# A change to a kernel

A Trainium2 kernel in raw Bass. Each change is traced through the code before it is run; then its result is given, and at the end why.

## The inputs

From the reference program:

~~~python
D_MODEL = 1024
BATCH = 1
SEQ = 256
DEPTH = 1
D_RNN = 1024
RG_BLOCKS = 4
RG_BW = D_RNN // RG_BLOCKS
CONV_W = 4
RG_C = 8.0
N_HEADS = 16
N_KV = 4
HEAD_DIM = 64
HPG = N_HEADS // N_KV
CMP_LEN = 32
CMP_STRIDE = 16
CMP_HID = 256
SEL_LEN = 64
SEL_TOPN = 16
WINDOW = 512
Q_BLK = 64
D_FF = -(-8 * D_MODEL // (3 * 256)) * 256
EPS = 1e-6
FORCE_SCORE = 1e6
Q_W = N_HEADS * HEAD_DIM
KV_W = N_KV * HEAD_DIM
IN_SPLITS = (D_RNN, D_RNN, Q_W, KV_W, KV_W, KV_W, KV_W, KV_W, KV_W, 3 * N_HEADS, 2 * D_MODEL)
D_IN = sum(IN_SPLITS)
kernel_name = "hawk_nsa_parallel_gated_hybrid"
_drawn_inputs = setup_inputs
def setup_inputs(seed: int = 0) -> dict:
    key = jax.random.key(seed)
    ks = jax.random.split(key, 32)
    f32 = jnp.float32
    L = DEPTH
    def nrm(k, shape, fan_in):
        return jax.random.normal(k, shape, f32) * (fan_in ** -0.5)
    a0 = jax.random.uniform(ks[8], (L, D_RNN), f32, 0.9, 0.999)
    return {
        "x": jax.random.normal(ks[0], (BATCH, SEQ, D_MODEL), f32),
        "norm1": 1.0 + 0.02 * jax.random.normal(ks[1], (L, D_MODEL), f32),
        "w_in": nrm(ks[2], (L, D_MODEL, D_IN), D_MODEL),
        "conv_w": nrm(ks[3], (L, CONV_W, D_RNN), CONV_W),
        "conv_b": 0.01 * jax.random.normal(ks[4], (L, D_RNN), f32),
        "rg_wa": nrm(ks[5], (L, RG_BLOCKS, RG_BW, RG_BW), RG_BW),
        "rg_ba": 0.01 * jax.random.normal(ks[6], (L, D_RNN), f32),
        "rg_wi": nrm(ks[7], (L, RG_BLOCKS, RG_BW, RG_BW), RG_BW),
        "rg_bi": 0.01 * jax.random.normal(ks[9], (L, D_RNN), f32),
        "rg_lambda": jnp.log(a0) - jnp.log1p(-a0),
        "q_norm": 1.0 + 0.02 * jax.random.normal(ks[10], (L, HEAD_DIM), f32),
        "k_norm": 1.0 + 0.02 * jax.random.normal(ks[11], (L, 3, HEAD_DIM), f32),
        "cmp_pos_k": 0.02 * jax.random.normal(ks[12], (L, CMP_LEN, HEAD_DIM), f32),
        "cmp_pos_v": 0.02 * jax.random.normal(ks[13], (L, CMP_LEN, HEAD_DIM), f32),
        "cmp_k_w1": nrm(ks[14], (L, CMP_LEN * HEAD_DIM, CMP_HID), CMP_LEN * HEAD_DIM),
        "cmp_k_w2": nrm(ks[15], (L, CMP_HID, HEAD_DIM), CMP_HID),
        "cmp_v_w1": nrm(ks[16], (L, CMP_LEN * HEAD_DIM, CMP_HID), CMP_LEN * HEAD_DIM),
        "cmp_v_w2": nrm(ks[17], (L, CMP_HID, HEAD_DIM), CMP_HID),
        "w_rg_out": nrm(ks[18], (L, D_RNN, D_MODEL), D_RNN),
        "w_nsa_out": nrm(ks[19], (L, Q_W, D_MODEL), Q_W),
        "w_o": nrm(ks[20], (L, D_MODEL, D_MODEL), D_MODEL),
        "norm2": 1.0 + 0.02 * jax.random.normal(ks[21], (L, D_MODEL), f32),
        "w_gate": nrm(ks[22], (L, D_MODEL, D_FF), D_MODEL),
        "w_up": nrm(ks[23], (L, D_MODEL, D_FF), D_MODEL),
        "w_down": nrm(ks[24], (L, D_FF, D_MODEL), D_FF),
    }
def setup_inputs(seed=0):
    import zlib
    import numpy as np
    out = dict(_drawn_inputs(seed))
    spreads = {}
    factors = {'norm1': 6.776,
     'conv_b': 7.174,
     'rg_ba': 38.505,
     'rg_bi': 34.521,
     'q_norm': 8.0,
     'k_norm': 8.0,
     'cmp_pos_k': 41.208,
     'cmp_pos_v': 64.0,
     'norm2': 13.037}
    for name, (base, spread) in spreads.items():
        noise = np.random.default_rng([zlib.crc32(name.encode()), seed]).standard_normal(out[name].shape)
        drawn = base * np.exp(spread * noise) if base else spread * noise
        out[name] = __import__('jax').numpy.asarray(drawn.astype(out[name].dtype))
    for name, factor in factors.items():
        out[name] = (out[name] * factor).astype(out[name].dtype)
    return out
~~~

## The kernel

This version passes the check below. Parts that the changes do not touch are left out, as marked.

~~~python
from contextlib import ExitStack
import numpy as np
import concourse.bass as bass
from concourse import mybir
F32 = mybir.dt.float32
F32R = mybir.dt.float32r
ALU = mybir.AluOpType
ACT = mybir.ActivationFunctionType
AX = mybir.AxisListType.X
P = 128
S = 256
D = 1024
T2 = S // P
KC = D // P
HEADS, GROUPS, DH = 16, 4, 64
DFF = 2816
FF = DFF // P
CONV = 4
EPS = 1e-6
NEG = -float(2 ** 120)
SCALE = DH ** -0.5
SLOT = 2048
ORDER = [("rx", 4), ("kk", 2), ("rg", 2), ("kc", 1), ("vc", 1), ("qa", 2), ("w1k", 2), ("qb", 2), ("w1v", 2), ("vv", 2),
         ("ry", 4), ("rgo", 4), ("mg", 8), ("nso", 4), ("wo", 4), ("gu", FF), ("dn", FF // 2)]
FIRST = {}
NSLOT = 0
for _name, _n in ORDER:
    FIRST[_name] = NSLOT
    NSLOT += _n
ACC_ORDER = [("rx", 4), ("kk", 2), ("rg", 8), ("kc", 1), ("vc", 1), ("qa", 2), ("w1k", 1), ("qb", 2), ("w1v", 1),
             ("vv", 2), ("ry", 4), ("rgo", 4), ("mg", 8), ("nso", 4), ("wo", 4), ("gu", FF), ("dn", 4)]
USE = {}
_u = 0
for _name, _n in ACC_ORDER:
    USE[_name] = _u
    _u += _n
MISC_ORDER = [("xT", 4), ("ng", 1), ("ngT", 1), ("kT", 4), ("hidk", 1), ("qTa", 2), ("kcn", 1), ("kcT", 1),
              ("qTb", 2), ("hidv", 1), ("cmps", 2), ("vrep", 1), ("pcT", 1), ("att", 4 * HEADS), ("mT", 4), ("hT2", 4)]
MISC = {}
_u = 0
for _name, _n in MISC_ORDER:
    MISC[_name] = _u
    _u += _n
RAW = 3
HL = 3
AHEAD = HL - 1
RG_A = FIRST["rg"] + 3
RG_SQ = FIRST["rg"] + 7
RG_ROOT = RG_SQ + 1
RG_SCAN = (FIRST["rg"] + 9, FIRST["rg"] + 11)
SPLIT_LAST = {15, FIRST["rg"], FIRST["rg"] + 1, FIRST["nso"] + 3, FIRST["wo"], FIRST["wo"] + 3, FIRST["wo"] + 4, FIRST["dn"]}
HEAD0 = FIRST["ry"]
G1, G2, CW, CB, BA, BI, LAM, QN, KN, PK, PV, NPRM = 0, 8, 16, 48, 56, 64, 72, 80, 81, 84, 100, 116
NG_W, W2K, W2V, NSMALL = 0, 384, 512, 640
def hybrid_layer(nc, x, stream, small_w, params, out):
    ctx = ExitStack()
    with ctx:
        def sb(name, shape, dt=F32):
            return ctx.enter_context(nc.sbuf_tensor(name, shape, dt))
        def sem(name):
            return ctx.enter_context(nc.semaphore(name))
# ... lines 62 to 65 left out
        scr = sb("scr", [P, 6144])
        h_hi = sb("h_hi", [P, KC, S], F32R)
        h_lo = sb("h_lo", [P, KC, S], F32R)
# ... lines 69 to 71 left out
        vcx = sb("vcx", [P, 2, 8, DH])
        pcT = sb("pcT", [P, 2, S])
# ... lines 74 to 78 left out
        ident = sb("ident", [P, P])
# ... lines 80 to 82 left out
        bd = sb("bd", [P, 8])
# ... lines 84 to 87 left out
        gates = sb("gates", [P, T2, 3, HEADS])
        gtmp = sb("gtmp", [48, S])
        sm = sb("sm", [P, 13, 8])
        cst = sb("cst", [P, 4, 32])
        ast = sb("ast", [P, 5, 4])
        psum = [ctx.enter_context(nc.psum_tensor(f"bank{b}", [P, 512], F32)) for b in range(8)]
# ... lines 94 to 101 left out
        hid = [v_sb[0:64, 0, 256 * j:256 * (j + 1)] for j in range(2)]
        kcn = v_sb[0:64, 1, 0:P]
        kcsq = v_sb[0:64, 1, P:P + 64]
        cexp = scr[:, 2048:2560]
        A = scr[:, 0:2048].rearrange("p (m s) -> p m s", m=KC)
        B = scr[:, 2048:4096].rearrange("p (m s) -> p m s", m=KC)
        C = scr[:, 4096:6144].rearrange("p (m s) -> p m s", m=KC)
# ... lines 109 to 134 left out
        def f(ap):
            return ap.bitcast(F32)
        def acc(u):
            return psum[u % 4]
        def misc(m):
            return psum[4 + m % 4]
        o_bank = misc(MISC["att"] + 3)[:, S:2 * S]
        def misc_count(m):
            return m + 1 if m < MISC["att"] else m + 1 - 4 * HEADS
# ... lines 144 to 147 left out
        acc_free = [sem(f"acc_free{i}") for i in range(4)]
        misc_done = sem("misc_done")
        s_done, ta_done, tb_done = sem("s_done"), sem("ta_done"), sem("tb_done")
        misc_free = [sem(f"misc_free{i}") for i in range(4)]
# ... lines 152 to 160 left out
        hid_ready, hid_hi, hid_lo = sem("hid_ready"), sem("hid_hi"), sem("hid_lo")
        c_copied = sem("c_copied")
        kcn_ready, c_shift, c_exp, c_ready = sem("kcn_ready"), sem("c_shift"), sem("c_exp"), sem("c_ready")
# ... lines 164 to 172 left out
        ya_ready, g0_tanh, m_gated, g1_ready = sem("ya_ready"), sem("g0_tanh"), sem("m_gated"), sem("g1_ready")
        merged = sem("merged")
        x1_ready, silu_ready, a_prod, a_hi_ready, a_lo_ready = sem("x1_ready"), sem("silu_ready"), sem("a_prod"), sem("a_hi_ready"), sem("a_lo_ready")
        wo_half, u_ready = sem("wo_half"), sem("u_ready")
        dn_done, res_ready, stored = sem("dn_done"), sem("res_ready"), sem("stored")
        act_chain, dve_chain, pool_chain = sem("act_chain"), sem("dve_chain"), sem("pool_chain")
        def wait_acc_free(eng, u):
            if u >= 4:
                eng.wait_ge(acc_free[u % 4], u // 4)
        def wait_misc_free(eng, m):
            if m >= 4:
                eng.wait_ge(misc_free[m % 4], m // 4)
        def wait_misc_read(eng, m):
            eng.wait_ge(misc_free[m % 4], m // 4 + 1)
        NORM_X, NORM_K, NORM_Q0, NORM_Q1, NORM_KC, NORM_X1 = range(6)
        NORM_SHAPE = [(P, 2), (P, 16), (P, 16), (P, 16), (64, 1), (P, 2)]
        RS_BEFORE = [0, 1, 3, 5, 7, 8]
        def rs_count(n, t=0):
            return RS_BEFORE[n] + t + 1
        def rs_wide(n, t, shape):
            r = rs[:, n, 8 * t:8 * t + 8]
            for _ in range(len(shape) - 2):
                r = r.unsqueeze(len(r.shape))
            return r.broadcast_to(shape)
# ... lines 197 to 200 left out
            def load(i, r):
                sp.dma_start(raw[:, r, :], stream[bass.ds(i, 1), :, :].rearrange("o p n -> (o p) n")).then_inc(landed[r], 16)
# ... lines 203 to 238 left out
            def rsqrt(n, t=0, w=None):
                p = NORM_SHAPE[n][0]
                w = w or NORM_SHAPE[n][1]
                pool.wait_ge(ms_ready, rs_count(n, t))
                c = slice(w * t, w * t + w)
                pool.tensor_tensor(rs[0:p, n, c], ms[0:p, n, c], half[0:p, 0:w], ALU.pow).then_inc(rs_ready, 1)
# ... lines 245 to 274 left out
        def _(sc):
# ... lines 276 to 278 left out
            def split_hi(i):
                if i >= NSLOT:
                    return
                sc.wait_ge(landed[i % RAW], 16 * (i // RAW + 1))
                if i >= HL:
                    sc.wait_ge(slot_done, i - HL + 1)
                sc.activation(w_hi[:, i % HL, :], raw[:, i % RAW, :], ACT.Copy).then_inc(hi_ready, 1)
            def acc_ready(slot):
                sc.wait_ge(slot_done, slot + 1)
# ... lines 288 to 293 left out
            def unit_hi(m, j, gain_col):
                sc.wait_ge(misc_done, misc_count(m))
                for e in range(2):
                    c = 2 * j + e
                    ins = sc.activation(h_hi[:, c, :], misc(m)[:, e * S:(e + 1) * S], ACT.Copy,
                                        scale=prm[:, gain_col + c:gain_col + c + 1])
                ins.then_inc(evac_hi, 1)
# ... lines 301 to 306 left out
            def squares_and_copy(name, first_slot, use, dst, n, copied):
                acc_ready(first_slot + 1)
                if n > NORM_K:
                    sc.wait_ge(sq_summed, 2 * (n - NORM_K))
                for t in range(T2):
                    sc.activation(sq[:, t, :], acc(use + t)[:, :], ACT.Square).then_inc(squares, 1)
                for t in range(T2):
                    sc.activation(dst[:, t, :], acc(use + t)[:, :], ACT.Copy).then_inc(acc_free[(use + t) % 4], 1)
            for i in range(NSLOT + 2):
# ... lines 316 to 320 left out
                if 1 <= h <= HEADS:
                    m = MISC["att"] + 4 * (h - 1)
                    sc.wait_ge(ta_done, h)
                    if h >= 2:
                        sc.wait_ge(o_done, h - 1)
                    sc.activation(pTa, misc(m + 2)[:, :], ACT.Copy).then_inc(misc_free[(m + 2) % 4], 1)
                    sc.wait_ge(tb_done, h)
                    sc.activation(pTb, misc(m + 3)[:, 0:256], ACT.Copy).then_inc(misc_free[(m + 3) % 4], 1)
                for v in range(2):
                    if i == FIRST["ry"] + 3 + 2 * v:
                        u = USE["ry"] + 2 * v + 1
                        sc.wait_ge(acc_free[u % 4], u // 4 + 1)
                        sc.activation(B[:, 4 * v:4 * v + 4, :], B[:, 4 * v:4 * v + 4, :],
                                      ACT.Gelu_apprx_tanh).then_inc(gelu_ready, 1)
                if 0 <= h < HEADS:
# ... lines 336 to 339 left out
                    for j, (a, b) in enumerate(((0, 128), (128, 256), (256, 512), (512, 768))):
# ... lines 341 to 343 left out
                                            scale=SCALE, accum_out=ast[:, 2, j:j + 1])
                        if j % 2 == 1:
                            ins.then_inc(misc_free[(m + j // 2) % 4], 1)
                for v in range(2):
                    if i == FIRST["ry"] + 3 + 2 * v:
                        for n in (2 * v, 2 * v + 1):
                            sc.wait_ge(y_ready, n + 1)
# ... lines 351 to 379 left out
                for pnl, name in enumerate(("qa", "qb")):
                    if i == FIRST[name] + 2:
                        if pnl == 0:
                            sc.wait_ge(z_lo_ready, 2)
                        squares_and_copy("q", FIRST[name], USE[name],
                                         qz[:, :, pnl * 512:(pnl + 1) * 512], NORM_Q0 + pnl, q_copied)
                    if i == FIRST[name] + 5 - pnl:
                        for v in range(2):
                            m = MISC[("qTa", "qTb")[pnl]] + v
                            sc.wait_ge(misc_done, misc_count(m))
                            pr = 4 * pnl + 2 * v
                            for e in range(2):
# ... lines 392 to 409 left out
                if i == FIRST["w1k"] + 4:
                    sc.wait_ge(misc_done, misc_count(MISC["kcn"]))
                    sc.activation(kcsq, misc(MISC["kcn"])[0:64, 0:64], ACT.Square,
                                  accum_out=ss[0:64, NORM_KC, 0:1]).then_inc(squares, 1)
                if i == FIRST["w1k"] + 6:
                    sc.wait_ge(misc_done, misc_count(MISC["kcT"]))
                    sc.activation(kc_hh, misc(MISC["kcT"])[:, 0:64], ACT.Copy, scale=prm[:, KN:KN + 1]).then_inc(evac_hi, 1)
                if i == HEAD0 - 1:
                    sc.wait_ge(c_shift, 1)
                    sc.activation(cexp, cexp, ACT.Exp, scale=SCALE).then_inc(c_exp, 1)
                r = i - FIRST["rx"] - 2
                if 0 <= r < 4:
                    sc.wait_ge(xr_ready, r + 1)
# ... lines 423 to 458 left out
                if i == RG_ROOT:
                    sc.wait_ge(asq_used, 3)
                    sc.activation(Dr[:, :, :], Dr[:, :, :], ACT.Sqrt, scale=0.25).then_inc(root_ready, 1)
                r = i - FIRST["ry"] - 1
                if 0 <= r < 4:
                    acc_ready(FIRST["ry"] + r)
                    u = USE["ry"] + r
                    sc.activation(B[:, 2 * r:2 * r + 2, :], acc(u)[:, :].rearrange("p (m s) -> p m s", m=2),
                                  ACT.Copy).then_inc(acc_free[u % 4], 1)
                for pnl in range(2):
                    if i == FIRST["rgo"] + pnl + 3:
# ... lines 470 to 517 left out
        def _(ve):
            chain = [0]
            def link(ins):
                chain[0] += 1
                ins.then_inc(dve_chain, 1)
                ve.wait_ge(dve_chain, chain[0])
            def split_lo(i):
                if i >= NSLOT:
                    return
                ve.wait_ge(hi_ready, i + 1)
                ve.tensor_tensor(w_lo[:, i % HL, :], raw[:, i % RAW, :], f(w_hi[:, i % HL, :]),
                                 ALU.subtract).then_inc(lo_ready, 1)
            def mean(n, scale):
                p, w = NORM_SHAPE[n]
                ve.tensor_scalar(ms[0:p, n, 0:w], ss[0:p, n, 0:w], scale, EPS, ALU.mult, ALU.add).then_inc(ms_ready, 1)
# ... lines 533 to 564 left out
            def unit_lo(m, j, gain_col, count):
                ve.wait_ge(evac_hi, count)
                for e in range(2):
                    c = 2 * j + e
                    ins = ve.scalar_tensor_tensor(out=h_lo[:, c, :], in0=misc(m)[:, e * S:(e + 1) * S],
                                                  scalar=prm[:, gain_col + c:gain_col + c + 1],
                                                  in1=f(h_hi[:, c, :]), op0=ALU.mult, op1=ALU.subtract)
                ins.then_inc(misc_free[m % 4], 1)
# ... lines 573 to 580 left out
            def sums(n, count):
                for t in range(T2):
                    c = slice(8 * t, 8 * t + 8)
                    ve.wait_ge(squares, count + t + 1)
                    ve.tensor_reduce(ss[:, n, c], sq[:, t, :].rearrange("p (h d) -> p h d", d=DH), AX, ALU.add).then_inc(sq_summed, 1)
                    ve.wait_ge(sq_summed, 2 * (n - NORM_K) + t + 1)
                    ve.tensor_scalar(ms[:, n, c], ss[:, n, c], 1.0 / DH, EPS, ALU.mult, ALU.add).then_inc(ms_ready, 1)
            for i in range(NSLOT + 2):
                h = i - HEAD0
                if h >= 3 and h % 2 == 1 and h <= HEADS + 1:
                    pair = (h - 3) // 2
                    ve.wait_ge(o_hi, pair + 1)
                    ve.tensor_tensor(oT[:, pair, 1, :], o_bank, f(oT[:, pair, 0, :]),
                                     ALU.subtract).then_inc(o_ready, 1)
                if 0 <= h < HEADS:
                    m = MISC["att"] + 4 * h
                    for t in range(T2):
                        ve.wait_ge(s_done, 2 * h + t + 1)
# ... lines 599 to 616 left out
                for v in range(2):
                    if i == FIRST["ry"] + 3 + 2 * v:
                        for n in (2 * v, 2 * v + 1):
                            ve.wait_ge(y_hi_ready, n + 1)
                            ve.tensor_tensor(y_lo[:, 2 * n:2 * n + 2, :], A[:, 2 * n:2 * n + 2, :], f(y_hi[:, 2 * n:2 * n + 2, :]),
                                             ALU.subtract).then_inc(y_lo_ready, 1)
                if i == HEAD0:
                    m = MISC["pcT"]
                    ve.wait_ge(misc_done, misc_count(m))
                    ve.tensor_copy(pcT[:, :, :].rearrange("p a s -> p (a s)"), misc(m)[:, :]).then_inc(misc_free[m % 4], 1)
                if i not in SPLIT_LAST:
                    split_lo(i + AHEAD)
                if i == FIRST["kk"] + 3:
                    for t in range(T2):
                        ve.wait_ge(rs_ready, rs_count(NORM_K, t))
                        u = USE["kk"] + t
                        ve.wait_ge(acc_free[u % 4], u // 4 + 1)
                        ve.tensor_tensor(kn[:, t, :].rearrange("p (c e d) -> p c e d", c=8, e=2),
                                         kz[:, t, :].rearrange("p (c d) -> p c d", c=8).unsqueeze(2).broadcast_to([P, 8, 2, DH]),
# ... lines 636 to 679 left out
                if i == FIRST["kk"] + 4:
                    for g in range(GROUPS):
                        m = MISC["kT"] + g
                        ve.wait_ge(evac_hi, 4 + g + 1)
                        for b in range(2):
                            ins = ve.scalar_tensor_tensor(out=k_ll[:, g, b * S:(b + 1) * S], in0=misc(m)[:, b * S:(b + 1) * S],
                                                          scalar=prm[:, KN + 1 + b:KN + 2 + b],
                                                          in1=f(k_hh[:, g, b * S:(b + 1) * S]), op0=ALU.mult, op1=ALU.subtract)
                        ins.then_inc(misc_free[m % 4], 1)
                for pnl, name in enumerate(("qa", "qb")):
                    if i == FIRST[name] + 2:
                        sums(NORM_Q0 + pnl, 3 + 2 * pnl)
                    if i == FIRST[name] + 5 - pnl:
                        for v in range(2):
                            m = MISC[("qTa", "qTb")[pnl]] + v
                            pr = 4 * pnl + 2 * v
# ... lines 696 to 720 left out
                if i == FIRST["w1k"] + 5:
                    ve.wait_ge(rs_ready, rs_count(NORM_KC))
                    ve.tensor_scalar(kcn.rearrange("p (e d) -> p e d", e=2),
                                     misc(MISC["kcn"])[0:64, 0:64].unsqueeze(1).broadcast_to([64, 2, DH]),
                                     rs[0:64, NORM_KC, 0:1], None, ALU.mult).then_inc(misc_free[MISC["kcn"] % 4], 1)
                if i == FIRST["w1k"] + 6:
                    m = MISC["kcT"]
                    ve.wait_ge(evac_hi, 13)
                    ve.scalar_tensor_tensor(out=kc_ll, in0=misc(m)[:, 0:64], scalar=prm[:, KN:KN + 1], in1=f(kc_hh),
                                            op0=ALU.mult, op1=ALU.subtract).then_inc(misc_free[m % 4], 1)
                if i == HEAD0 - 1:
                    ex3 = cexp.rearrange("p (c n) -> p c n", n=16)
                    for t in range(T2):
                        m = MISC["cmps"] + t
                        ve.wait_ge(misc_done, misc_count(m))
                        ve.tensor_copy(cexp[:, t * S:(t + 1) * S], misc(m)[:, 0:S]).then_inc(c_copied, 1)
                    for t in range(T2):
                        m = MISC["cmps"] + t
                        ve.wait_ge(c_copied, t + 1)
                        ct = cexp[:, t * S:(t + 1) * S]
                        ve.tensor_tensor(ct, misc(m)[:, S:2 * S], ct, ALU.add).then_inc(misc_free[m % 4], 1)
                    wait_misc_read(ve, m)
                    link(ve.tensor_reduce(cst[:, 0, :], ex3, AX, ALU.max))
                    link(ve.tensor_scalar(cst[:, 1, :], cst[:, 0, :], -1e30, None, ALU.max))
                    ve.tensor_tensor(ex3, ex3, cst[:, 1, :].unsqueeze(2).broadcast_to([P, 32, 16]), ALU.subtract).then_inc(c_shift, 1)
                    ve.wait_ge(c_exp, 1)
                    link(ve.tensor_reduce(cst[:, 0, :], ex3, AX, ALU.add))
                    link(ve.tensor_scalar(cst[:, 2, :], cst[:, 0, :], 1e-30, None, ALU.max))
                    link(ve.reciprocal(cst[:, 3, :], cst[:, 2, :]))
                    link(ve.tensor_tensor(cst[:, 2, :].rearrange("p (t h) -> p t h", t=T2),
                                          cst[:, 3, :].rearrange("p (t h) -> p t h", t=T2), gates[:, :, 0, :], ALU.mult))
                    ve.tensor_tensor(ex3, ex3, cst[:, 2, :].unsqueeze(2).broadcast_to([P, 32, 16]), ALU.mult).then_inc(c_ready, 1)
                if i == HEAD0 - 1:
                    m = MISC["vrep"]
                    ve.wait_ge(misc_done, misc_count(m))
                    for hf in range(2):
                        ins = ve.tensor_tensor(vcx[:, hf, :, :], misc(m)[:, hf * DH:(hf + 1) * DH].unsqueeze(1).broadcast_to([P, 8, DH]),
                                               bd[:, :].unsqueeze(2).broadcast_to([P, 8, DH]), ALU.mult)
                    ins.then_inc(misc_free[m % 4], 1)
                r = i - FIRST["rx"] - 2
                if 0 <= r < 4:
                    ve.wait_ge(xr_hi, r + 1)
                    ve.tensor_tensor(y_lo[:, 2 * r:2 * r + 2, :], A[:, 2 * r:2 * r + 2, :], f(y_hi[:, 2 * r:2 * r + 2, :]),
                                     ALU.subtract).then_inc(xr_lo, 1)
                r = i - FIRST["rx"] - 1
                if 0 <= r < 4:
# ... lines 767 to 849 left out
                        ve.tensor_tensor(xs[:, t, 512:1024], acc(USE["wo"] + 2 + t)[:, :], xs[:, t, 512:1024], ALU.add).then_inc(x1_ready, 1)
# ... lines 851 to 882 left out
                    ve.tensor_tensor(xv, acc(USE["dn"] + 2 * t + n)[:, :], xv, ALU.add).then_inc(res_ready, 1)
        @block.tensor
        def _(pe):
            def three(out_, l_hi, l_lo, r_hi, r_lo, start, stop):
                pe.matmul(out_, l_hi, r_hi, start=start, stop=False)
                pe.matmul(out_, l_hi, r_lo, start=False, stop=False)
                return pe.matmul(out_, l_lo, r_hi, start=False, stop=stop)
            def slot_ready(i):
                pe.wait_ge(lo_ready, i + 1)
            def direct(i, u, a_h, a_l, units=None):
                slot_ready(i)
                wait_acc_free(pe, u)
                s = i % HL
                for mt in range(2):
                    for k in range(KC):
                        if units is not None and mt == 0 and k % 2 == 0:
                            wait_misc_read(pe, units + k // 2)
                        c = k * 256 + mt * P
                        ins = three(acc(u)[:, mt * S:(mt + 1) * S], w_hi[:, s, c:c + P], w_lo[:, s, c:c + P],
                                    a_h[:, k, :], a_l[:, k, :], k == 0, k == KC - 1)
                ins.then_inc(slot_done, 1)
# ... lines 904 to 919 left out
            def h_of(t_):
                return lambda k, t: t_[:, k, t * P:(t + 1) * P]
            def o_of(e):
                return lambda k, t: oT[:, k, e, t * P:(t + 1) * P]
            def transposed_unit(m, src, j):
                wait_misc_free(pe, m)
                for e in range(2):
                    for t in range(T2):
                        c = 2 * j + e
                        ins = pe.transpose(misc(m)[:, e * S + t * P:e * S + (t + 1) * P], src[:, t, c * P:(c + 1) * P], ident[:, :])
                ins.then_inc(misc_done, 1)
            def merged_transposed(v):
                pe.wait_ge(merged, 2 * v + 2)
                for j in (2 * v, 2 * v + 1):
                    transposed_unit(MISC["mT"] + j, mrg, j)
            pe.wait_ge(consts, 4)
            def keep_busy(n):
                for _ in range(n):
                    pe.transpose(psum[3][:, 0:P], ident[:, :], ident[:, :])
# ... lines 939 to 958 left out
            def turn_a(h):
                m = MISC["att"] + 4 * h + 2
                pe.wait_ge(prob_ready, h + 1)
                wait_misc_free(pe, m)
                for b, t, src in ((0, 0, 0), (0, 1, 256), (1, 0, 128), (1, 1, 512)):
                    ins = pe.transpose(misc(m)[:, b * S + t * P:b * S + (t + 1) * P], prob[:, src:src + P], ident[:, :])
                ins.then_inc(ta_done, 1)
            def turn_b(h):
                m = MISC["att"] + 4 * h + 3
                wait_misc_free(pe, m)
                if h >= 2 and h % 2 == 0:
                    pe.wait_ge(o_ready, h // 2)
                for b, src in ((0, 384), (1, 640)):
                    ins = pe.transpose(misc(m)[:, b * P:(b + 1) * P], prob[:, src:src + P], ident[:, :])
                ins.then_inc(tb_done, 1)
            def values(h):
                g = h // (HEADS // GROUPS)
                m = MISC["att"] + 4 * h + 2
                o = o_bank[64 * (h % 2):64 * (h % 2) + 64, :]
                wait_misc_read(pe, m)
                wait_misc_read(pe, m + 1)
                for b in range(2):
                    pe.matmul(o, v_sb[:, 0, b * S + g * DH:b * S + (g + 1) * DH], pTa[:, b * S:(b + 1) * S],
                              start=b == 0, stop=False)
                pe.matmul(o, vcx[:, h // 8, h % 8, :], pcT[:, h // 8, :], start=False, stop=True)
# ... lines 984 to 986 left out
                ins.then_inc(o_done, 1)
            for i in range(NSLOT):
                h = i - HEAD0
                if h == 0:
                    m = MISC["pcT"]
                    pe.wait_ge(c_ready, 1)
                    wait_misc_free(pe, m)
                    for hf in range(2):
                        for t in range(T2):
                            ins = pe.transpose(misc(m)[:, hf * S + t * P:hf * S + (t + 1) * P],
                                               cexp[:, t * S + hf * P:t * S + (hf + 1) * P], ident[:, :])
                    ins.then_inc(misc_done, 1)
                if 1 <= h <= HEADS:
                    turn_a(h - 1)
                if 0 <= h < HEADS:
# ... lines 1002 to 1004 left out
                for name in ("kc", "vc", "rx", "ry", "gu"):
                    r = i - FIRST[name]
                    if 0 <= r < dict(ORDER)[name]:
                        units = {FIRST["rx"]: MISC["xT"], FIRST["gu"]: MISC["hT2"]}.get(i)
                        direct(i, USE[name] + r, h_hi, h_lo, units)
                for name in ("kk", "vv", "qa", "qb", "mg"):
                    r = i - FIRST[name]
                    if 0 <= r < dict(ORDER)[name]:
# ... lines 1013 to 1090 left out
                if i == FIRST["kk"] + 3:
                    pe.wait_ge(kn_ready, 2)
                    for g in range(GROUPS):
                        m = MISC["kT"] + g
                        wait_misc_free(pe, m)
                        for b in range(2):
                            for t in range(T2):
                                c = (4 * b + g) * P
                                ins = pe.transpose(misc(m)[:, b * S + t * P:b * S + (t + 1) * P], kn[:, t, c:c + P], ident[:, :])
                        ins.then_inc(misc_done, 1)
                if i == FIRST["w1k"] + 2 or i == FIRST["w1v"] + 2:
                    j = 0 if i == FIRST["w1k"] + 2 else 1
                    m = MISC["hidk"] if j == 0 else MISC["hidv"]
                    pe.wait_ge(hid_ready, j + 1)
                    wait_misc_free(pe, m)
                    for c in range(2):
                        ins = pe.transpose(misc(m)[:, 64 * c:64 * c + 64], hid[j][:, c * P:(c + 1) * P], ident[0:64, 0:64])
                    ins.then_inc(misc_done, 1)
                if i == FIRST["w1k"] + 3:
# ... lines 1110 to 1112 left out
                    for c in range(2):
                        w = slice(W2K + 64 * c, W2K + 64 * c + 64)
                        l = slice(64 * c, 64 * c + 64)
                        ins = three(misc(m)[0:64, 0:64], hidk_hi[:, l], hidk_lo[:, l], sw_hi[:, w], sw_lo[:, w], c == 0, c == 1)
                    ins.then_inc(misc_done, 1)
                if i == FIRST["w1k"] + 5:
                    m = MISC["kcT"]
                    wait_misc_read(pe, MISC["kcn"])
                    wait_misc_free(pe, m)
                    pe.transpose(misc(m)[:, 0:64], kcn, ident[0:64, 0:64]).then_inc(misc_done, 1)
                for pnl, name in enumerate(("qa", "qb")):
                    if i == FIRST[name] + 4 - pnl:
                        pe.wait_ge(qn_ready, 2 * pnl + 2)
                        for v in range(2):
                            m = MISC[("qTa", "qTb")[pnl]] + v
                            wait_misc_free(pe, m)
                            for jj in range(2):
                                for t in range(T2):
                                    c = (4 * pnl + 2 * v + jj) * P
                                    ins = pe.transpose(misc(m)[:, jj * S + t * P:jj * S + (t + 1) * P], qz[:, t, c:c + P], ident[:, :])
                            ins.then_inc(misc_done, 1)
                if i == HEAD0 - 2:
                    m = MISC["cmps"]
                    wait_misc_read(pe, MISC["kcT"])
                    wait_misc_read(pe, MISC["qTb"] + 1)
                    pe.wait_ge(masks_r, 1)
                    for t in range(T2):
# ... lines 1140 to 1179 left out
def _chunks(w, n):
    return w.reshape(-1, 128, n).transpose(1, 0, 2)
def _direct(w):
    c = _chunks(w, w.shape[1])
    return [c[:, :, 256 * j:256 * (j + 1)].reshape(128, SLOT) for j in range(w.shape[1] // 256)]
def _panels(w, halves_first=False):
    c = _chunks(w, w.shape[1])
    n = w.shape[1] // 512
    order = [(j, e) for e in range(2) for j in range(n)] if halves_first else [(j, e) for j in range(n) for e in range(2)]
    return [c[:, 4 * e:4 * e + 4, 512 * j:512 * (j + 1)].reshape(128, SLOT) for j, e in order]
# ... lines 1190 to 1193 left out
    rx, ry, q, kc, vc, ks, vs, kw, vw, ng, mg = [w_in[:, at[i]:at[i + 1]] for i in range(11)]
    def pairs(w):
        return w.reshape(1024, 2, 2, 64).transpose(0, 2, 1, 3).reshape(1024, 256)
# ... lines 1197 to 1204 left out
    gu = np.concatenate([a["w_gate"][0].reshape(1024, FF, 1, 128), a["w_up"][0].reshape(1024, FF, 1, 128)], 2)
    slots += _direct(gu.reshape(1024, 2 * DFF))
    dn = _chunks(a["w_down"][0], 1024)
    slots += [dn[:, 2 * r:2 * r + 2].reshape(128, SLOT) for r in range(FF // 2)]
    stream = np.ascontiguousarray(np.stack(slots, 0))
    def cols(v):
        return v.reshape(-1, 128).T
    small = np.concatenate([_chunks(ng, 48).reshape(128, 384), _chunks(a["cmp_k_w2"][0], 64).reshape(128, 128),
                            _chunks(a["cmp_v_w2"][0], 64).reshape(128, 128)], 1)
    def both(v):
        return np.concatenate([v, v]).reshape(128, 1)
# ... lines 1216 to 1222 left out
def kernel(**inputs):
    import concourse.bacc as _bacc
    from concourse.bass_utils import run_bass_kernel_spmd as _run
    nc = _bacc.Bacc("TRN2", target_bir_lowering=False, num_devices=1)
    arrays = lay_out(inputs)
    args = [nc.dram_tensor(n, a.shape, mybir.dt.from_np(a.dtype), kind="ExternalInput").ap() for n, a in arrays.items()]
    res = nc.dram_tensor("out_dram", (S, D), F32, kind="ExternalOutput").ap()
    hybrid_layer(nc, *args, res)
    r = _run(nc, [arrays], core_ids=[0])
    return r.results[0]["out_dram"].reshape(1, S, D)
~~~

## The check

Each version is built for the chip and then run in the instruction-level simulator with its race detector on. The run must end, and the outputs must be finite and agree with the reference within bounds. A version can fail by a data race, a semaphore race, a deadlock, NaN or inf, wrong values, a read of memory that it has not written, or a refusal by the build. The simulator fills memory that was never written with NaN and refuses most reads of bytes that still belong to an earlier tile.

## Change 1, to the kernel above

~~~diff
--- before.py
+++ after.py
@@ -28,14 +28,15 @@
     FIRST[_name] = NSLOT
     NSLOT += _n
 ACC_ORDER = [("rx", 4), ("kk", 2), ("rg", 8), ("kc", 1), ("vc", 1), ("qa", 2), ("w1k", 1), ("qb", 2), ("w1v", 1),
-             ("vv", 2), ("ry", 4), ("rgo", 4), ("mg", 8), ("nso", 4), ("wo", 4), ("gu", FF), ("dn", 4)]
+             ("vv", 2), ("ry0", 1), ("pcT", 1), ("ry1", 3), ("rgo", 4), ("mg", 8), ("nso", 4), ("wo", 4), ("gu", FF), ("dn", 4)]
 USE = {}
 _u = 0
 for _name, _n in ACC_ORDER:
     USE[_name] = _u
     _u += _n
+USE_RY = [USE["ry0"]] + [USE["ry1"] + _n for _n in range(3)]
 MISC_ORDER = [("xT", 4), ("ng", 1), ("ngT", 1), ("kT", 4), ("hidk", 1), ("qTa", 2), ("kcn", 1), ("kcT", 1),
-              ("qTb", 2), ("hidv", 1), ("cmps", 2), ("vrep", 1), ("pcT", 1), ("att", 4 * HEADS), ("mT", 4), ("hT2", 4)]
+              ("qTb", 2), ("hidv", 1), ("cmps", 2), ("vrep", 1), ("att", 4 * HEADS), ("mT", 4), ("hT2", 4)]
 MISC = {}
 _u = 0
 for _name, _n in MISC_ORDER:
@@ -102,7 +103,7 @@
         hid = [v_sb[0:64, 0, 256 * j:256 * (j + 1)] for j in range(2)]
         kcn = v_sb[0:64, 1, 0:P]
         kcsq = v_sb[0:64, 1, P:P + 64]
-        cexp = scr[:, 2048:2560]
+        cexp = scr[:, 4096:4608]
         A = scr[:, 0:2048].rearrange("p (m s) -> p m s", m=KC)
         B = scr[:, 2048:4096].rearrange("p (m s) -> p m s", m=KC)
         C = scr[:, 4096:6144].rearrange("p (m s) -> p m s", m=KC)
@@ -173,7 +174,7 @@
         ya_ready, g0_tanh, m_gated, g1_ready = sem("ya_ready"), sem("g0_tanh"), sem("m_gated"), sem("g1_ready")
         merged = sem("merged")
         x1_ready, silu_ready, a_prod, a_hi_ready, a_lo_ready = sem("x1_ready"), sem("silu_ready"), sem("a_prod"), sem("a_hi_ready"), sem("a_lo_ready")
-        wo_half, u_ready = sem("wo_half"), sem("u_ready")
+        wo_half, u_ready, pcT_done = sem("wo_half"), sem("u_ready"), sem("pcT_done")
         dn_done, res_ready, stored = sem("dn_done"), sem("res_ready"), sem("stored")
         act_chain, dve_chain, pool_chain = sem("act_chain"), sem("dve_chain"), sem("pool_chain")
         def wait_acc_free(eng, u):
@@ -328,7 +329,7 @@
                     sc.activation(pTb, misc(m + 3)[:, 0:256], ACT.Copy).then_inc(misc_free[(m + 3) % 4], 1)
                 for v in range(2):
                     if i == FIRST["ry"] + 3 + 2 * v:
-                        u = USE["ry"] + 2 * v + 1
+                        u = USE_RY[2 * v + 1]
                         sc.wait_ge(acc_free[u % 4], u // 4 + 1)
                         sc.activation(B[:, 4 * v:4 * v + 4, :], B[:, 4 * v:4 * v + 4, :],
                                       ACT.Gelu_apprx_tanh).then_inc(gelu_ready, 1)
@@ -344,6 +345,9 @@
                                             scale=SCALE, accum_out=ast[:, 2, j:j + 1])
                         if j % 2 == 1:
                             ins.then_inc(misc_free[(m + j // 2) % 4], 1)
+                if i == HEAD0:
+                    sc.wait_ge(c_shift, 1)
+                    sc.activation(cexp, cexp, ACT.Exp, scale=SCALE).then_inc(c_exp, 1)
                 for v in range(2):
                     if i == FIRST["ry"] + 3 + 2 * v:
                         for n in (2 * v, 2 * v + 1):
@@ -383,7 +387,7 @@
                             sc.wait_ge(z_lo_ready, 2)
                         squares_and_copy("q", FIRST[name], USE[name],
                                          qz[:, :, pnl * 512:(pnl + 1) * 512], NORM_Q0 + pnl, q_copied)
-                    if i == FIRST[name] + 5 - pnl:
+                    if i == FIRST[name] + 5:
                         for v in range(2):
                             m = MISC[("qTa", "qTb")[pnl]] + v
                             sc.wait_ge(misc_done, misc_count(m))
@@ -411,12 +415,9 @@
                     sc.wait_ge(misc_done, misc_count(MISC["kcn"]))
                     sc.activation(kcsq, misc(MISC["kcn"])[0:64, 0:64], ACT.Square,
                                   accum_out=ss[0:64, NORM_KC, 0:1]).then_inc(squares, 1)
-                if i == FIRST["w1k"] + 6:
+                if i == FIRST["w1k"] + 7:
                     sc.wait_ge(misc_done, misc_count(MISC["kcT"]))
                     sc.activation(kc_hh, misc(MISC["kcT"])[:, 0:64], ACT.Copy, scale=prm[:, KN:KN + 1]).then_inc(evac_hi, 1)
-                if i == HEAD0 - 1:
-                    sc.wait_ge(c_shift, 1)
-                    sc.activation(cexp, cexp, ACT.Exp, scale=SCALE).then_inc(c_exp, 1)
                 r = i - FIRST["rx"] - 2
                 if 0 <= r < 4:
                     sc.wait_ge(xr_ready, r + 1)
@@ -462,7 +463,7 @@
                 r = i - FIRST["ry"] - 1
                 if 0 <= r < 4:
                     acc_ready(FIRST["ry"] + r)
-                    u = USE["ry"] + r
+                    u = USE_RY[r]
                     sc.activation(B[:, 2 * r:2 * r + 2, :], acc(u)[:, :].rearrange("p (m s) -> p m s", m=2),
                                   ACT.Copy).then_inc(acc_free[u % 4], 1)
                 for pnl in range(2):
@@ -592,6 +593,21 @@
                     ve.wait_ge(o_hi, pair + 1)
                     ve.tensor_tensor(oT[:, pair, 1, :], o_bank, f(oT[:, pair, 0, :]),
                                      ALU.subtract).then_inc(o_ready, 1)
+                if i == HEAD0:
+                    ex3 = cexp.rearrange("p (c n) -> p c n", n=16)
+                    for t in range(T2):
+                        m = MISC["cmps"] + t
+                        ve.wait_ge(misc_done, misc_count(m))
+                        ve.tensor_copy(cexp[:, t * S:(t + 1) * S], misc(m)[:, 0:S]).then_inc(c_copied, 1)
+                    for t in range(T2):
+                        m = MISC["cmps"] + t
+                        ve.wait_ge(c_copied, t + 1)
+                        ct = cexp[:, t * S:(t + 1) * S]
+                        ve.tensor_tensor(ct, misc(m)[:, S:2 * S], ct, ALU.add).then_inc(misc_free[m % 4], 1)
+                    wait_misc_read(ve, m)
+                    link(ve.tensor_reduce(cst[:, 0, :], ex3, AX, ALU.max))
+                    link(ve.tensor_scalar(cst[:, 1, :], cst[:, 0, :], -1e30, None, ALU.max))
+                    ve.tensor_tensor(ex3, ex3, cst[:, 1, :].unsqueeze(2).broadcast_to([P, 32, 16]), ALU.subtract).then_inc(c_shift, 1)
                 if 0 <= h < HEADS:
                     m = MISC["att"] + 4 * h
                     for t in range(T2):
@@ -621,11 +637,27 @@
                             ve.tensor_tensor(y_lo[:, 2 * n:2 * n + 2, :], A[:, 2 * n:2 * n + 2, :], f(y_hi[:, 2 * n:2 * n + 2, :]),
                                              ALU.subtract).then_inc(y_lo_ready, 1)
                 if i == HEAD0:
-                    m = MISC["pcT"]
-                    ve.wait_ge(misc_done, misc_count(m))
-                    ve.tensor_copy(pcT[:, :, :].rearrange("p a s -> p (a s)"), misc(m)[:, :]).then_inc(misc_free[m % 4], 1)
+                    ex3 = cexp.rearrange("p (c n) -> p c n", n=16)
+                    ve.wait_ge(c_exp, 1)
+                    link(ve.tensor_reduce(cst[:, 0, :], ex3, AX, ALU.add))
+                    link(ve.tensor_scalar(cst[:, 2, :], cst[:, 0, :], 1e-30, None, ALU.max))
+                    link(ve.reciprocal(cst[:, 3, :], cst[:, 2, :]))
+                    link(ve.tensor_tensor(cst[:, 2, :].rearrange("p (t h) -> p t h", t=T2),
+                                          cst[:, 3, :].rearrange("p (t h) -> p t h", t=T2), gates[:, :, 0, :], ALU.mult))
+                    ve.tensor_tensor(ex3, ex3, cst[:, 2, :].unsqueeze(2).broadcast_to([P, 32, 16]), ALU.mult).then_inc(c_ready, 1)
                 if i not in SPLIT_LAST:
                     split_lo(i + AHEAD)
+                if i == HEAD0:
+                    m = MISC["vrep"]
+                    ve.wait_ge(misc_done, misc_count(m))
+                    for hf in range(2):
+                        ins = ve.tensor_tensor(vcx[:, hf, :, :], misc(m)[:, hf * DH:(hf + 1) * DH].unsqueeze(1).broadcast_to([P, 8, DH]),
+                                               bd[:, :].unsqueeze(2).broadcast_to([P, 8, DH]), ALU.mult)
+                    ins.then_inc(misc_free[m % 4], 1)
+                if i == HEAD0 + 1:
+                    u = USE["pcT"]
+                    ve.wait_ge(pcT_done, 1)
+                    ve.tensor_copy(pcT[:, :, :].rearrange("p a s -> p (a s)"), acc(u)[:, :]).then_inc(acc_free[u % 4], 1)
                 if i == FIRST["kk"] + 3:
                     for t in range(T2):
                         ve.wait_ge(rs_ready, rs_count(NORM_K, t))
@@ -689,7 +721,7 @@
                 for pnl, name in enumerate(("qa", "qb")):
                     if i == FIRST[name] + 2:
                         sums(NORM_Q0 + pnl, 3 + 2 * pnl)
-                    if i == FIRST[name] + 5 - pnl:
+                    if i == FIRST[name] + 5:
                         for v in range(2):
                             m = MISC[("qTa", "qTb")[pnl]] + v
                             pr = 4 * pnl + 2 * v
@@ -723,40 +755,11 @@
                     ve.tensor_scalar(kcn.rearrange("p (e d) -> p e d", e=2),
                                      misc(MISC["kcn"])[0:64, 0:64].unsqueeze(1).broadcast_to([64, 2, DH]),
                                      rs[0:64, NORM_KC, 0:1], None, ALU.mult).then_inc(misc_free[MISC["kcn"] % 4], 1)
-                if i == FIRST["w1k"] + 6:
+                if i == FIRST["w1k"] + 7:
                     m = MISC["kcT"]
                     ve.wait_ge(evac_hi, 13)
                     ve.scalar_tensor_tensor(out=kc_ll, in0=misc(m)[:, 0:64], scalar=prm[:, KN:KN + 1], in1=f(kc_hh),
                                             op0=ALU.mult, op1=ALU.subtract).then_inc(misc_free[m % 4], 1)
-                if i == HEAD0 - 1:
-                    ex3 = cexp.rearrange("p (c n) -> p c n", n=16)
-                    for t in range(T2):
-                        m = MISC["cmps"] + t
-                        ve.wait_ge(misc_done, misc_count(m))
-                        ve.tensor_copy(cexp[:, t * S:(t + 1) * S], misc(m)[:, 0:S]).then_inc(c_copied, 1)
-                    for t in range(T2):
-                        m = MISC["cmps"] + t
-                        ve.wait_ge(c_copied, t + 1)
-                        ct = cexp[:, t * S:(t + 1) * S]
-                        ve.tensor_tensor(ct, misc(m)[:, S:2 * S], ct, ALU.add).then_inc(misc_free[m % 4], 1)
-                    wait_misc_read(ve, m)
-                    link(ve.tensor_reduce(cst[:, 0, :], ex3, AX, ALU.max))
-                    link(ve.tensor_scalar(cst[:, 1, :], cst[:, 0, :], -1e30, None, ALU.max))
-                    ve.tensor_tensor(ex3, ex3, cst[:, 1, :].unsqueeze(2).broadcast_to([P, 32, 16]), ALU.subtract).then_inc(c_shift, 1)
-                    ve.wait_ge(c_exp, 1)
-                    link(ve.tensor_reduce(cst[:, 0, :], ex3, AX, ALU.add))
-                    link(ve.tensor_scalar(cst[:, 2, :], cst[:, 0, :], 1e-30, None, ALU.max))
-                    link(ve.reciprocal(cst[:, 3, :], cst[:, 2, :]))
-                    link(ve.tensor_tensor(cst[:, 2, :].rearrange("p (t h) -> p t h", t=T2),
-                                          cst[:, 3, :].rearrange("p (t h) -> p t h", t=T2), gates[:, :, 0, :], ALU.mult))
-                    ve.tensor_tensor(ex3, ex3, cst[:, 2, :].unsqueeze(2).broadcast_to([P, 32, 16]), ALU.mult).then_inc(c_ready, 1)
-                if i == HEAD0 - 1:
-                    m = MISC["vrep"]
-                    ve.wait_ge(misc_done, misc_count(m))
-                    for hf in range(2):
-                        ins = ve.tensor_tensor(vcx[:, hf, :, :], misc(m)[:, hf * DH:(hf + 1) * DH].unsqueeze(1).broadcast_to([P, 8, DH]),
-                                               bd[:, :].unsqueeze(2).broadcast_to([P, 8, DH]), ALU.mult)
-                    ins.then_inc(misc_free[m % 4], 1)
                 r = i - FIRST["rx"] - 2
                 if 0 <= r < 4:
                     ve.wait_ge(xr_hi, r + 1)
@@ -889,11 +892,13 @@
                 return pe.matmul(out_, l_lo, r_hi, start=False, stop=stop)
             def slot_ready(i):
                 pe.wait_ge(lo_ready, i + 1)
-            def direct(i, u, a_h, a_l, units=None):
+            def direct(i, u, a_h, a_l, units=None, between=None):
                 slot_ready(i)
                 wait_acc_free(pe, u)
                 s = i % HL
                 for mt in range(2):
+                    if mt == 1 and between is not None:
+                        between()
                     for k in range(KC):
                         if units is not None and mt == 0 and k % 2 == 0:
                             wait_misc_read(pe, units + k // 2)
@@ -932,6 +937,15 @@
                 pe.wait_ge(merged, 2 * v + 2)
                 for j in (2 * v, 2 * v + 1):
                     transposed_unit(MISC["mT"] + j, mrg, j)
+            def compressed_transposed():
+                u = USE["pcT"]
+                pe.wait_ge(c_ready, 1)
+                wait_acc_free(pe, u)
+                for hf in range(2):
+                    for t in range(T2):
+                        ins = pe.transpose(acc(u)[:, hf * S + t * P:hf * S + (t + 1) * P],
+                                           cexp[:, t * S + hf * P:t * S + (hf + 1) * P], ident[:, :])
+                ins.then_inc(pcT_done, 1)
             pe.wait_ge(consts, 4)
             def keep_busy(n):
                 for _ in range(n):
@@ -977,6 +991,10 @@
                 o = o_bank[64 * (h % 2):64 * (h % 2) + 64, :]
                 wait_misc_read(pe, m)
                 wait_misc_read(pe, m + 1)
+                if h == 0:
+                    u = USE["pcT"]
+                    wait_misc_read(pe, MISC["vrep"])
+                    pe.wait_ge(acc_free[u % 4], u // 4 + 1)
                 for b in range(2):
                     pe.matmul(o, v_sb[:, 0, b * S + g * DH:b * S + (g + 1) * DH], pTa[:, b * S:(b + 1) * S],
                               start=b == 0, stop=False)
@@ -987,15 +1005,6 @@
                 ins.then_inc(o_done, 1)
             for i in range(NSLOT):
                 h = i - HEAD0
-                if h == 0:
-                    m = MISC["pcT"]
-                    pe.wait_ge(c_ready, 1)
-                    wait_misc_free(pe, m)
-                    for hf in range(2):
-                        for t in range(T2):
-                            ins = pe.transpose(misc(m)[:, hf * S + t * P:hf * S + (t + 1) * P],
-                                               cexp[:, t * S + hf * P:t * S + (hf + 1) * P], ident[:, :])
-                    ins.then_inc(misc_done, 1)
                 if 1 <= h <= HEADS:
                     turn_a(h - 1)
                 if 0 <= h < HEADS:
@@ -1006,7 +1015,8 @@
                     r = i - FIRST[name]
                     if 0 <= r < dict(ORDER)[name]:
                         units = {FIRST["rx"]: MISC["xT"], FIRST["gu"]: MISC["hT2"]}.get(i)
-                        direct(i, USE[name] + r, h_hi, h_lo, units)
+                        direct(i, USE_RY[r] if name == "ry" else USE[name] + r, h_hi, h_lo, units,
+                               compressed_transposed if i == HEAD0 + 1 else None)
                 for name in ("kk", "vv", "qa", "qb", "mg"):
                     r = i - FIRST[name]
                     if 0 <= r < dict(ORDER)[name]:
@@ -1098,9 +1108,8 @@
                                 c = (4 * b + g) * P
                                 ins = pe.transpose(misc(m)[:, b * S + t * P:b * S + (t + 1) * P], kn[:, t, c:c + P], ident[:, :])
                         ins.then_inc(misc_done, 1)
-                if i == FIRST["w1k"] + 2 or i == FIRST["w1v"] + 2:
-                    j = 0 if i == FIRST["w1k"] + 2 else 1
-                    m = MISC["hidk"] if j == 0 else MISC["hidv"]
+                if i == FIRST["w1k"] + 2:
+                    j, m = 0, MISC["hidk"]
                     pe.wait_ge(hid_ready, j + 1)
                     wait_misc_free(pe, m)
                     for c in range(2):
@@ -1115,13 +1124,13 @@
                         l = slice(64 * c, 64 * c + 64)
                         ins = three(misc(m)[0:64, 0:64], hidk_hi[:, l], hidk_lo[:, l], sw_hi[:, w], sw_lo[:, w], c == 0, c == 1)
                     ins.then_inc(misc_done, 1)
-                if i == FIRST["w1k"] + 5:
+                if i == FIRST["w1k"] + 6:
                     m = MISC["kcT"]
                     wait_misc_read(pe, MISC["kcn"])
                     wait_misc_free(pe, m)
                     pe.transpose(misc(m)[:, 0:64], kcn, ident[0:64, 0:64]).then_inc(misc_done, 1)
                 for pnl, name in enumerate(("qa", "qb")):
-                    if i == FIRST[name] + 4 - pnl:
+                    if i == FIRST[name] + 4:
                         pe.wait_ge(qn_ready, 2 * pnl + 2)
                         for v in range(2):
                             m = MISC[("qTa", "qTb")[pnl]] + v
@@ -1131,7 +1140,14 @@
                                     c = (4 * pnl + 2 * v + jj) * P
                                     ins = pe.transpose(misc(m)[:, jj * S + t * P:jj * S + (t + 1) * P], qz[:, t, c:c + P], ident[:, :])
                             ins.then_inc(misc_done, 1)
-                if i == HEAD0 - 2:
+                if i == FIRST["w1v"] + 2:
+                    j, m = 1, MISC["hidv"]
+                    pe.wait_ge(hid_ready, j + 1)
+                    wait_misc_free(pe, m)
+                    for c in range(2):
+                        ins = pe.transpose(misc(m)[:, 64 * c:64 * c + 64], hid[j][:, c * P:(c + 1) * P], ident[0:64, 0:64])
+                    ins.then_inc(misc_done, 1)
+                if i == HEAD0 - 1:
                     m = MISC["cmps"]
                     wait_misc_read(pe, MISC["kcT"])
                     wait_misc_read(pe, MISC["qTb"] + 1)
~~~

### Trace

1. The hunks in order.
   - `ACC_ORDER`/`MISC_ORDER`: pcT moves from the misc ring to the acc ring, and `USE_RY` is new.
   - `cexp` moves from scr 2048:2560 to scr 4096:4608.
   - `pcT_done` is a new semaphore.
   - ScalarE: gelu and ry copies use `USE_RY`; the cexp Exp moves to i == HEAD0; qTb evacuation is at qb+5, kcT at w1k+7.
   - VectorE: the cmps copy/add/shift moves to the head of HEAD0, the normalise step before `split_lo`, vrep after it, the pcT copy to HEAD0+1, qTb/kcT as on ScalarE.
   - TensorE: `direct` gets `between`; `compressed_transposed` is new; `values(0)` gets two waits; the pcT block at h == 0 goes; kcT goes to w1k+6, qTb to qb+4, hidv after them, cmps to HEAD0-1.

2. Slots: rx 0-3, kk 4-5, rg 6-7, kc 8, vc 9, qa 10-11, w1k 12-13, qb 14-15, w1v 16-17, vv 18-19, ry 20-23, rgo 24-27. HEAD0 = 20. Acc uses after the change: vv 22-23, ry0 24, pcT 25, ry1 26-28, rgo 29-32, mg 33-40, nso 41-44, wo 45-48, gu 49-70, dn 71-74. Thus `USE_RY` = [24, 26, 27, 28]. Misc: hidk 10, qTa 11-12, kcn 13, kcT 14, qTb 15-16, hidv 17, cmps 18-19, vrep 20, att 21-84, mT 85-88.

3. Is `misc_done` still incremented in misc order? TensorE i=14: hidk, then qTa. i=15: kcn. i=18: kcT (w1k+6), then the q loop with qb+4 (15, 16), then the moved hidv block (17). i=19: cmps (18, 19). The hidv move is what keeps 17 behind 16. `misc_count(mT)` = 86-64 = 22, which is 21 pre-attention uses plus 1, so the lost pcT increment is accounted for. The vrep increment is in unseen lines; VectorE formerly waited for it at i=19, so it is issued by then. Its place relative to cmps inside i=19 is not printed.

4. Does `evac_hi` 13 still mean kcT? On ScalarE the q block with `FIRST[name] + 5` (19 for qb) stands above the `w1k + 7` block (also 19). Formerly both met at 18 in the same code order. 13 therefore keeps its meaning on VectorE.

5. Misc bank frees. kcT, m=14: misc_free[2] >= 3, uses 2, 6, 10. hidv, m=17: misc_free[1] >= 4, the last being kcn, read by VectorE at i=17. cmps at TensorE i=19 waits for kcT and qTb+1, both released at i=19 by VectorE without needing cmps. vrep, m=20: misc_free[0] >= 5, the last being qTb+1. Scores of head 0 use m=21 (after hidv) and m=22: misc_free[2] >= 5, released by the cmps add, which now precedes the `s_done` wait on VectorE at i=20. Had it stayed behind that wait, it would be a cycle; it is ahead of it, so no cycle arises.

6. `turn_a(0)`, m=23, needs misc_free[3] >= 5 (cmps t=1). `turn_b(0)`, m=24, needs misc_free[0] >= 6, given by vrep at the end of VectorE i=20. `o_bank` is now misc(24), psum[4], right half; each att+4h+3 still falls in that bank, as does mT+3 = 88. The relative aliasing is unchanged.

7. Compressed softmax at i=20. VectorE: copy, add, reduce max, shift, `c_shift`; then head 0; then `ve.wait_ge(c_exp, 1)`. ScalarE: head 0 exps, then `sc.wait_ge(c_shift, 1)` and Exp. Could head 0 and c_exp wait on each other? Head 0 exps depend on VectorE's head part, which comes before the c_exp wait; the Exp depends on `c_shift`, earlier still. The steps inside use `link` as before, and `cst` is separate from `ast`. This closes without a cycle.

8. TensorE i=21: `turn_a(0)`, scores(1), `turn_b(0)`, then `direct(21, u=26)`. slot_ready is 22, from VectorE i=19. acc_free[2] >= 6 needs use 22, vv's first result; formerly u=25 needed use 21. Can the vv evacuation sit behind something that needs slot 21? Its lines are unseen; kk and q panels are taken at FIRST+2, which for vv would be i=20, ahead of the new `pcT_done` wait at i=21. On the printed lines no cycle can be shown.

9. `between` runs after mt=0 has ended with stop at k=7. It waits `c_ready` (VectorE i=20, before any i=21 wait) and acc_free[1] >= 6 (use 21, w1v). It writes psum[1] while direct's output is psum[2]; no accumulation group is open in either. The four fp32 transposes fill 512 columns, one 2 KiB bank. `pcT_done` is attached to the last transpose; the Trainium skill's TensorE page states that matmuls complete in program order, so it covers all four.

10. VectorE i=21 copies `acc(25)` after `pcT_done`, incrementing acc_free[1] to 7. `values(0)` waits acc_free[1] >= 25//4+1 = 7 and misc_free[0] >= 6 for vrep, so pcT and vcx have landed before the third matmul. Could `values(0)` block VectorE's copy? Before that copy VectorE needs head 1 exps, thus ScalarE's pTb for head 0, thus `turn_b(0)`. `values(0)` itself waits on pTb's read (`m + 1`), so `turn_b(0)` must precede it. ScalarE waits `o_done` only from h >= 2. There is no loop here.

11. ry and later. Copy r at i=21..24 releases banks 0, 2, 3, 0. Gelu at i=23: u=26, acc_free[2] >= 7; at i=25: u=28, acc_free[0] >= 8, use 28 being the eighth in that bank. TensorE u=28 needs ry0's copy from ScalarE i=21. rgo 29-32 needs 25, 26, 27, 28; the last still waits on ry3 as before. The dn uses 71-74 remain four different banks. `keep_busy` writes psum[3]; its calls are not printed.

12. B and C. ry0's copy writes B[:, 0:2] at ScalarE i=21, while the cexp transposes now run inside slot 21. With the old address that would race; the new one is C[:, 0:2]. Is C dead between i=20 and slot 21? The scan ends at `RG_SCAN` = 15 and 17. The later product is read from A (`y_lo` from A), with gelu in B; where the scan result is kept is not printed. Nothing printed names C as live, so no fault can be charged.

13. Moved reads: hid[1] and kcn alias v_sb and are transposed at TensorE i=18. A copy of the vv result follows slot 19's matmuls, which complete after them. qz is likewise read at 18, ahead of slot 19.

14. Small operands: `acc(u)[:, :]` into a 512-wide pcT view is a PSUM read by VectorE, which is legal; nothing new touches GpSimd. One more semaphore stays small in number beside the 256 on the core, of which some are reserved.

15. Weighing: no printed line gives a cycle, an unordered pair or a wrong count. The riskiest new access is cexp in C; next is direct(21) reusing vv's bank, closed by `wait_acc_free` if evacuation is at i=20. The pcT hand-over is closed by `pe.wait_ge(acc_free[u % 4], u // 4 + 1)`. The forecast is a pass.

Verdict before the run: it passes the check (chance of passing: 80 in 100).

### Result

The version passed the check.

## Why change 1 passed

A near version failed with a data race:

~~~text
RaceCondition: Single-core race (core 0)
WRITE(pcT) without proper synchronization with prior op READ(pcT) which is PE instruction #976, but this WRITE is only synchronized with PE instructions through #949.
Prior Instruction I-2932 :  PE Matmult out=[dt.float32@bank4_set+256:[[512, 64], [1, 256]]] in=[dt.float32@pcT_set:[[512, 128], [1, 256]], dt.float32@vcx_set:[[1024, 128], [1, 64]]] start_tensor_calc=False stop_tensor_calc=True tile_size=(128, 64) tile_position=(0, 0) 
Current Instruction I-1355 : DVE TensorCopy wait:S[pcT_done]>=1 out=[dt.float32@pcT_set:[[512, 128], [1, 512]]] in=[dt.float32@bank1_set:[[512, 128], [1, 512]]]  update:S[acc_free1]++1
~~~

From that version to this one:

~~~diff
--- before.py
+++ after.py
@@ -992,4 +992,8 @@
                 wait_misc_read(pe, m)
                 wait_misc_read(pe, m + 1)
+                if h == 0:
+                    u = USE["pcT"]
+                    wait_misc_read(pe, MISC["vrep"])
+                    pe.wait_ge(acc_free[u % 4], u // 4 + 1)
                 for b in range(2):
                     pe.matmul(o, v_sb[:, 0, b * S + g * DH:b * S + (g + 1) * DH], pTa[:, b * S:(b + 1) * S],
~~~

The easiest break was the pcT hand-over. Before the change `pcT` was misc use 21. `turn_b(0)` used misc 25 in the same bank, so its `wait_misc_free` demanded misc_free[1] >= 6, which included VectorE's pcT copy. `values(0)` runs after that, through `wait_misc_read(pe, m + 1)`. Moving pcT to acc use 25 removes this cover: att is now 21 to 84, and `turn_b(0)` waits misc_free[0] >= 6, which covers vrep only.

The line that restores the order is `pe.wait_ge(acc_free[u % 4], u // 4 + 1)`, that is acc_free[1] >= 7, the increment VectorE's copy makes. The near version lacks it. There VectorE's TensorCopy into pcT waits only for `pcT_done`, which orders it after PE work through #949 (likely the last transpose), while PE matmul #976 reads pcT with vcx into bank4 at +256, the `o_bank` of `values`. Nothing ordered that read after the copy, so it could take data not yet written.

The rule comes from the code's semaphores and the message: a reader on another engine needs a wait on the writer's completion. The added `wait_misc_read(pe, MISC["vrep"])` repeats the threshold `turn_b(0)` already waits for, so the acc_free wait is likely the whole cure.

On a chip. No chip run of this version is shown, and a pass in the simulator leaves that open.

The trace in hindsight. Step 10 decided it: values(0) waits acc_free[1] >= 7, the count VectorE's pcT copy produces, and its argument that no loop closes holds. The trace did not say that the old misc ring gave this cover through `turn_b(0)`.

Steps 3, 8, 11 and 12 left points on unseen lines: the place of vrep's increment, the time of the vv evacuation, the `keep_busy` calls, and whether C is dead when cexp uses it. The pass settles these for the simulator: no race, cycle or wrong value came from them.

To carry over. When a buffer's hand-over moves from one bank ring to another, list which later waits on the old ring also ordered its readers, and check that each reader on another engine now comes after a wait that covers the copy's completion.
